# A change to a kernel

A Trainium2 kernel in Tile. Each change is traced through the code before it is run; then its result is given, and at the end why.

## The inputs

From the reference program:

~~~python
D_MODEL = 1024
BATCH = 1
SEQ = 128
DEPTH = 2
DEC_BATCH = 1
DEC_SEQ = 512
PAST_LEN = 128
GRID_W = 64
D_MIX = D_MODEL
A_HEADS = 4
A_QK = 64
A_V = 2 * A_QK
A_WIDTH = A_HEADS * A_V
B_HEADS = 4
B_DK = 64
B_DV = 64
B_WIDTH = B_HEADS * B_DV
B_QKV = B_HEADS * (2 * B_DK + B_DV)
C_HEADS = 4
C_DK = 64
C_DV = 64
C_KEYS = C_HEADS * C_DK
C_WIDTH = C_HEADS * C_DV
SHORT_CONV = 3
DELTA_CHUNK = 64
HGRN_CHUNK = 16
Q_BLOCK = 128
ROPE_BASE = 10000.0
D_FF = ((8 * D_MODEL // 3 + 255) // 256) * 256
ALPHA = (2 * DEPTH) ** 0.25
BETA_INIT = (8 * DEPTH) ** -0.25
LN_EPS = 1e-5
RMS_EPS = 1e-6
IN_SPLITS = (A_HEADS * 2 * A_QK, A_HEADS * 2 * A_QK, A_WIDTH,
             B_QKV, B_WIDTH, 2 * B_HEADS, 2 * B_HEADS,
             C_KEYS, 2 * C_KEYS, C_WIDTH, C_WIDTH)
D_IN = sum(IN_SPLITS)
kernel_name = 'hybrid_diff_delta_hgrn2_dit_step'
~~~

The reference program's inputs, by name, type and shape:

~~~text
x_prompt: float32 [1, 128, 1024]
x_sample: float32 [1, 512, 1024]
cache_attn_k: float32 [1, 2, 128, 4, 128]
cache_attn_v: float32 [1, 2, 128, 4, 128]
state_delta: float32 [1, 2, 2, 4, 64, 64]
state_hgrn: float32 [1, 2, 2, 4, 64, 64]
c: float32 [1, 1024]
c_ctx: float32 [1024]
w_mod: float32 [2, 1024, 6144]
b_mod: float32 [2, 6144]
w_in: float32 [2, 1024, 3856]
conv_w: float32 [2, 3, 768]
delta_a_log: float32 [2, 2, 4]
delta_dt_bias: float32 [2, 2, 4]
delta_norm: float32 [2, 64]
hgrn_lb: float32 [2, 2, 256]
hgrn_norm: float32 [2, 64]
diff_lambda: float32 [2, 4, 64]
diff_norm: float32 [2, 128]
w_out: float32 [2, 1024, 1024]
ln_g: float32 [2, 2, 1024]
ln_b: float32 [2, 2, 1024]
w_ffn_in: float32 [2, 1024, 5632]
w_ffn_out: float32 [2, 2816, 1024]
~~~

## The kernel

This version passes the check below. Parts that the changes do not touch are left out, as marked.

~~~python
import math
from contextlib import ExitStack
import numpy as np
import concourse.bass as bass
import concourse.tile as tile
from concourse import mybir
from concourse._compat import with_exitstack
F32 = mybir.dt.float32
F32R = mybir.dt.float32r
U8 = mybir.dt.uint8
AF = mybir.ActivationFunctionType
ALU = mybir.AluOpType
AX = mybir.AxisListType
PSUM = bass.MemoryType.PSUM
DRAM = bass.MemoryType.DRAM
P = 128
D = 1024
DEPTH = 2
NLAT = 512
NPRO = 128
NTOK = NLAT + NPRO
NT = NTOK // P
# ... lines 23 to 27 left out
HT = NTOK // 2
AH = 4
ALPHA = (2 * DEPTH) ** 0.25
LN_EPS = 1e-5
RMS_EPS = 1e-6
GRID_W = 64
C_AQ, C_AK, C_AV, C_BQKV, C_BG, C_CQ, C_CF, C_CI = 0, 512, 1024, 1536, 2304, 2576, 2832, 3344
NB = 272
# ... lines 36 to 42 stand in the diff
_CONST = {}
def _const_arrays():
    if _CONST:
        return _CONST["f"], _CONST["m"], _CONST["o"]
    r = np.arange(P)[:, None]
    t = np.arange(P)[None, :]
    same = (r // 64) == (t // 64)
    rc = r % 64
    tc = np.arange(64)[None, :]
    parts = {
        "ident": r == t,
        "sel": np.concatenate([r % 32 == 0, r % 32 == 1], 1),
        "bo": np.concatenate([r < 64, r >= 64], 1),
        "identc": rc == tc,
# ... lines 57 to 62 left out
        "mstr": np.concatenate([rc > tc, rc < tc], 1),
        "blk": (rc // 16) == (tc // 16),
        "tri": np.concatenate([((rc // 16) == (tc // 16)) & (rc > tc), ((rc // 16) == (tc // 16)) & (rc < tc)], 1),
        "eye": (r % 16) == np.arange(16)[None, :],
        "minc": np.concatenate([rc <= tc, rc >= tc], 1),
    }
    lv = []
    for b in (16, 32):
        blk = (rc // (2 * b)) == (tc // (2 * b))
        up_r, up_t = (rc // b) % 2, (tc // b) % 2
        lv += [blk & (up_r == 1) & (up_t == 0), blk & (up_r == 0) & (up_t == 1)]
    parts["lvl"] = np.concatenate(lv, 1)
    half, nf = 32, 16
# ... lines 76 to 78 left out
    pos = np.where((d < half)[:, None], (tok // GRID_W)[None, :], (tok % GRID_W)[None, :]).astype(np.float32)
    ang = pos * inv_freq[d % nf][:, None]
    sgn = np.where((d % half) < nf, -1.0, 1.0).astype(np.float32)[:, None]
    parts["cos"] = np.cos(ang)
    parts["sin"] = np.sin(ang) * sgn
    offs, cols, n = {}, [], 0
    for k, a in parts.items():
        a = np.ascontiguousarray(np.broadcast_to(a, (P, a.shape[1])).astype(np.float32))
# ... lines 87 to 93 stand in the diff
    return _CONST["f"], _CONST["m"], _CONST["o"]
@with_exitstack
def tile_trunk(
    ctx: ExitStack,
    tc: tile.TileContext,
    x_prompt, x_sample, cache_attn_k, cache_attn_v, state_delta, state_hgrn, c, c_ctx,
    w_mod, b_mod, w_in, conv_w, delta_a_log, delta_dt_bias, delta_norm, hgrn_lb, hgrn_norm,
    diff_lambda, diff_norm, w_out, ln_g, ln_b, w_ffn_in, w_ffn_out, constf, constm,
    y_prompt, y_sample, new_attn_k, new_attn_v, new_state_delta, new_state_hgrn,
):
# ... lines 104 to 106 left out
    cp = ctx.enter_context(tc.tile_pool(name="cp", bufs=1, side="left"))
    praw = ctx.enter_context(tc.tile_pool(name="praw", bufs=3, side="left"))
    phl = ctx.enter_context(tc.tile_pool(name="phl", bufs=4, side="left"))
    HL = {"seq": [(phl, "hl", 4)], "i": 0}
    dr = ctx.enter_context(tc.tile_pool(name="dr", bufs=1, space=DRAM))
    PS = {}
    psp = ctx.enter_context(tc.tile_pool(name="ps", bufs=1, space=PSUM))
# ... lines 114 to 120 left out
        PSQ["tiles"] = PSQ["pool"].__enter__()
# ... lines 122 to 127 left out
    def ps_next(cls, shape, name):
# ... lines 129 to 131 left out
        pair = t in ("Q", "R")
# ... lines 133 to 135 left out
        ps = (psp if t[0] == "P" else PSQ["tiles"]).tile(shape, F32, tag=f"ps_{t}", name=name)
# ... lines 137 to 139 left out
    def psS(cls, name):
        ps = ps_next(cls, [P, 512], name)
        return ps[:, 0, :] if len(ps.shape) == 3 else ps
    psum_banks(True)
    psum_phase(t=PP2 + RR, m=PP1, x=QQ)
    V, A, G, S = nc.vector, nc.scalar, nc.gpsimd, nc.sync
    def mm(out, lhsT, rhs, start=True, stop=True, **kw):
        nc.tensor.matmul(out, lhsT, rhs, start=start, stop=stop, **kw)
    def tt(eng, out, a, b, op):
        return eng.tensor_tensor(out, a, b, op)
    def bc(ap, axis, n):
        a = ap.unsqueeze(axis)
        sh = list(a.shape)
        sh[axis] = n
        return a.to_broadcast(sh)
    loaded = {}
    def load_consts(pool, first, last):
        names = list(offs)
        names = names[names.index(first):names.index(last) + 1]
        a, b = offs[first][0], offs[last][1]
        t = pool.tile([P, b - a], F32, tag=f"c_{first}", name=f"c_{first}")
# ... lines 161 to 163 left out
    def K(name):
        return loaded[name]
# ... lines 166 to 176 left out
    xT = xTp.tile([P, 2, KT, NTOK], F32R, name="xT0")
# ... lines 178 to 181 left out
    load_consts(cp, "ident", "identc")
    ident = K("ident")
    cm = cp.tile([P, KT, 32], F32, name="cm")
    G.memset(cm, 0.0)
    psc = psS("x", "ps_c")
    nc.tensor.transpose(psc[:, :2 * KT], crow, ident[:2 * KT, :2 * KT])
# ... lines 188 to 190 left out
    prow = cp.tile([NR, P], F32, tag="prow", name="prow")
# ... lines 192 to 196 left out
    pcol = cp.tile([P, NR], F32, name="pcol")
# ... lines 198 to 200 left out
    AFFINE = ((V, V), (G, G))
    SHARED = [(3, 3), 3]
    def raw_unit(src, kt, n):
        raw = praw.tile([P, 1024], F32, tag="raw", name="raw")
        rv = raw[:, :kt * n].rearrange("p (k n) -> p k n", k=kt)
        S.dma_start(rv, src)
# ... lines 207 to 213 left out
    def unit(src, kt, n):
        raw, _ = raw_unit(src, kt, n)
        seq = [x_ for x_ in HL["seq"] for _ in range(x_[2])]
        hp_, tag, n_ = seq[HL["i"] % len(seq)]
        hl = hp_.tile([P, 2, 1024], F32R, tag=tag, bufs=n_, name="hl")
        HL["i"] += 1
        with behind():
            A.copy(hl[:, 0, :kt * n], raw[:, :kt * n])
            tt(V, hl[:, 1, :kt * n], raw[:, :kt * n], hl[:, 0, :kt * n].bitcast(F32), ALU.subtract)
        return hl[:, :, :kt * n].rearrange("p x (k n) -> p x k n", k=kt)
    PASSES = ((0, 0), (0, 1), (1, 0))
    def gemm_Ts(us, xT, name):
        out = [[] for _ in us]
        for h in range(2):
            for j, u in enumerate(us):
                ps = psS("g", f"{name}_{j}_{h}")
                for k in range(KT):
                    for i, (wi, xi) in enumerate(PASSES):
                        mm(ps[:, :320], u[:, wi, k, :], xT[:, xi, k, h * 320:(h + 1) * 320],
# ... lines 233 to 237 left out
    def gemm_N(ps, n, aT, tau, units, first=True, last=True):
        tot = sum(len(ks) for _, ks in units)
        j = 0
        for u, ks in units:
            for i, k in enumerate(ks):
                for q, (wi, xi) in enumerate(PASSES):
                    mm(ps[:, :n], (aT(xi, k) if callable(aT) else aT[:, xi, k])[:, tau * P:(tau + 1) * P], u[:, wi, i, :],
# ... lines 245 to 250 left out
    def bg_units(l):
        return [(rowunit(w_in[l], k0, nk, C_BG, NB), list(range(k0, k0 + nk))) for k0, nk in ((0, 3), (3, 3), (6, 2))]
    xr = ip.tile([P, KT, NTOK], F32, name="xr")
# ... lines 254 to 260 left out
    def load_x(tau):
        xt = ip.tile([P, D], F32, tag="xt", bufs=5, name=f"xt{tau}")
        S.dma_start(xt, xin(0, tau))
        for ka in (0, 4):
            pv = psS("t", f"pti{tau}_{ka}").rearrange("p (b t) -> p b t", t=P)
            for k in range(4):
                nc.tensor.transpose(pv[:, k, :], xt[:, (ka + k) * P:(ka + k + 1) * P], ident)
            o = xr[:, ka:ka + 4, tau * P:(tau + 1) * P]
            if ka:
                V.tensor_copy(o, pv)
            else:
                A.copy(o, pv)
    def piece():
        g, i, pc = pieces.pop(0)
        ps = psS("m", f"psm0_{i}_{g}")
        for k in range(KT):
            mm(ps[32 * (k % 4):32 * (k % 4) + 32, :256], cm[:, k, :], pc[:, k, :], start=(k < 4), stop=(k >= 4))
        ms = ip.tile([P, 256], F32, tag="msi", bufs=2, name=f"msi{g}_{i}")
        V.tensor_copy(ms, ps[:, :256])
        pq = psS("x", f"pmc{g}_{i}")
        for hf in range(2):
            mm(pq[:, 2 * hf:2 * hf + 2], ms[:, hf * P:(hf + 1) * P], K("sel"))
        ks = slice(2 * g, 2 * g + 2)
        V.scalar_tensor_tensor(mcol[:, i, ks], pq[:, :4].rearrange("p (h j) -> p h j", j=2), float(i),
                               bc(bcol[:, i, ks], 2, 2), ALU.add, ALU.add)
        if i == 0:
            for k in range(2 * g, 2 * g + 2):
                for j, cs in enumerate((slice(0, NLAT), slice(NLAT, NTOK))):
# ... lines 289 to 294 left out
    ps0 = psS("x", "ps_par")
    nc.tensor.transpose(ps0[:, :NR], prow, ident[:NR, :NR])
# ... lines 297 to 303 left out
    load_x(4)
    bgu = None
    for g in range(1, 4):
        load_piece(g, 1)
        piece()
        load_piece(g, 0)
# ... lines 310 to 319 stand in the diff
    lbs = cp.tile([P, 2, 2], F32, name="lbs")
    tt(V, lbm, lbx[:, :, 0, :], lbx[:, :, 1, :], ALU.max)
    for l in range(DEPTH):
        tt(V, lbe[:, :, l, :], lbx[:, :, l, :], lbm, ALU.subtract)
    A.activation(lbe, lbe, AF.Exp)
    tt(V, lbs, lbe[:, :, 0, :], lbe[:, :, 1, :], ALU.add)
# ... lines 326 to 328 left out
    lbv = cp.tile([P, DEPTH, 2, 2], F32, name="lbv")
    lbi = cp.tile([P, DEPTH, 2, 2], F32, name="lbi")
# ... lines 331 to 335 left out
    onesj = cp.tile([P, 2, 32], F32, tag="prow", name="onesj")
# ... lines 337 to 339 left out
    nhalf = cp.tile([P, 8], F32, name="nhalf")
    G.memset(nhalf, -0.5)
    prm = []
    for l in range(DEPTH):
        d = {}
        lam_init = 0.8 - 0.6 * math.exp(-0.3 * l)
        dl = cp.tile([P, 2, 2, 64], F32, tag="dl", name=f"dl{l}")
        S.dma_start(dl.rearrange("p a b d -> p (a b d)"),
                    diff_lambda[l].rearrange("f d -> (f d)").partition_broadcast(P))
        pr = cp.tile([P, 2, 64], F32, tag="dlp", name=f"dlp{l}")
        tt(V, pr, dl[:, :, 0, :], dl[:, :, 1, :], ALU.mult)
        sm = cp.tile([P, 2], F32, tag="dls", name=f"dls{l}")
        V.tensor_reduce(sm, pr, axis=AX.X, op=ALU.add)
        A.activation(sm, sm, AF.Exp)
        d["nlam"] = cp.tile([P, 1], F32, name=f"nlam{l}")
        tt(V, d["nlam"], sm[:, 1:2], sm[:, 0:1], ALU.subtract)
        V.tensor_scalar_add(d["nlam"], d["nlam"], -lam_init)
        d["dn"] = cp.tile([P, P], F32, name=f"dn{l}")
        S.dma_start(d["dn"], diff_norm[l].partition_broadcast(P))
        V.tensor_scalar_mul(d["dn"], d["dn"], 1.0 - lam_init)
        for nm, src in (("bn", delta_norm), ("cn", hgrn_norm)):
            d[nm] = cp.tile([P, 64], F32, name=f"{nm}{l}")
            S.dma_start(d[nm], src[l].partition_broadcast(P))
        ga = cp.tile([P, 2, 2, 4], F32, tag="ga", name=f"ga{l}")
# ... lines 364 to 367 left out
        d["ea"] = cp.tile([P, 2, 2, 2], F32, name=f"ea{l}")
        d["dt"] = cp.tile([P, 2, 2, 2], F32, name=f"dt{l}")
        for nm, i in (("ea", 0), ("dt", 1)):
            V.tensor_copy(d[nm], ga[:, i].rearrange("p d (a e) -> p e d a", e=2))
# ... lines 372 to 375 left out
    xs2 = [dr.tile([NTOK, D], F32, name=f"xf_{l}") for l in range(DEPTH - 1)]
    osc = [dr.tile([NTOK, 256], F32, name=f"osc{l}") for l in range(DEPTH)]
    gsc = [dr.tile([NTOK, 512], F32, name=f"gsc{l}") for l in range(DEPTH)]
    vsc = [dr.tile([NTOK, 512], F32, name=f"vsc{l}") for l in range(DEPTH)]
    cqs = [dr.tile([256, NTOK], F32, name=f"cqs{l}") for l in range(DEPTH)]
    cfs = [dr.tile([512, NTOK], F32, name=f"cfs{l}") for l in range(DEPTH)]
    cis = [dr.tile([NTOK, 256], F32, name=f"cis{l}") for l in range(DEPTH)]
    qksc = [dr.tile([2, AH, P, NTOK], F32, name=f"qksc{l}") for l in range(DEPTH)]
    qkhi = [dr.tile([2, AH, P, NLAT], F32, name=f"qkhi{l}") for l in range(DEPTH)]
    bm = cp.tile([P, 256], F32, name="mbias")
    G.memset(bm, 0.0)
    QR = [slice(j, j + 97, 32) for j in range(2)]
    def modulation(l, vecs):
        for i in vecs:
# ... lines 390 to 392 left out
            ps = psS("m", f"psm{l}_{i}")
            for k in range(KT):
                raw, _ = raw_unit(w_mod[l][k * P:(k + 1) * P, i * D:(i + 1) * D].unsqueeze(1), 1, D)
                for g in range(4):
                    mm(ps[32 * g:32 * g + 32, :256], cm[:, k, :], raw[:, g * 256:(g + 1) * 256],
# ... lines 398 to 400 left out
            ms = cp.tile([P, 256], F32, tag="ms", name=f"ms{l}_{i}")
# ... lines 402 to 405 left out
    def rowload(pool, src, tag, t=None):
        if t is None:
            t = pool.tile([P, D], F32, tag=tag, bufs=1, name=tag)
        S.dma_start(t, src.partition_broadcast(P))
# ... lines 410 to 412 left out
    def to_T(src, xT, tau, name, groups=((0, 4), (4, 8)), k0=0, cls="t"):
        for ka, kb in groups:
            nk = kb - ka
            pv = psS(cls, f"{name}_{ka}")[:, :nk * P].rearrange("p (b t) -> p b t", t=P)
            for k in range(nk):
                nc.tensor.transpose(pv[:, k, :], src[:, (ka + k - k0) * P:(ka + k + 1 - k0) * P], ident)
            hi = xT[:, 0, ka:kb, tau * P:(tau + 1) * P]
            last = [A.copy(hi, pv),
                    tt(V, xT[:, 1, ka:kb, tau * P:(tau + 1) * P], pv, hi.bitcast(F32), ALU.subtract)]
        return last
    def affine(l, si, mi, ln, pool, tag, bufs):
# ... lines 424 to 426 left out
        for j in range(2):
            for k, src in enumerate((rows[0][j], rows[1][j], ln_g[ln], ln_b[ln])):
                S.dma_start(v[16 * j:16 * j + 16, k], src if k < 2 else src.rearrange("(q n) -> q n", n=64))
# ... lines 430 to 436 left out
    def affine_rows(pool, l, si, mi, pre=None):
        return [[rowload(pool, modvec(l, i, j), f"{nm}{j}", pre and pre[2 * j + k])
                 for k, (i, nm) in enumerate(((si, "sc"), (mi, "sh")))] for j in range(2)]
    def ln_next(pool, r, st, mv, rs, rows, xT, tau, name, into=None):
# ... lines 441 to 444 left out
        if tau < (SHARED[0][CUR[0]] if name[0] == "a" else SHARED[1]):
# ... lines 446 to 448 left out
            for hf in range(2):
                cs = slice(hf * 512, hf * 512 + 512)
# ... lines 451 to 458 left out
    def ln_rest(r, mv, rs, g, b, dst):
        eng = AFFINE
        V.scalar_tensor_tensor(rs[:, :, 1], mv[:, :, 0], -1.0, rs[:, :, 0], ALU.mult, ALU.mult)
        for tau in range(NT):
            A.activation(r[tau], r[tau], AF.Identity, scale=rs[:, tau, 0:1], bias=rs[:, tau, 1:2])
            em, ea = eng[tau % len(eng)]
# ... lines 465 to 467 left out
    def ln_last(r, st, mv, rs, g, b, tau, dst):
# ... lines 469 to 472 left out
        if n < D:
            V.scalar_tensor_tensor(rs[:, tau, 1:2], mv[:, tau, 0:1], -1.0, rs[:, tau, 0:1], ALU.mult, ALU.mult)
            A.activation(r[:, n:], r[:, n:], AF.Identity, scale=rs[:, tau, 0:1], bias=rs[:, tau, 1:2])
            tt(G, r[:, n:], r[:, n:], g[:, n:], ALU.mult)
            tt(G, r[:, n:], r[:, n:], b[:, n:], ALU.add)
            S.dma_start(dst[:, n:], r[:, n:])
# ... lines 479 to 559 stand in the diff
            x, nxt = X[tau], key_T(taus[i + 1]) if i + 1 < len(taus) else None
            ps = psS("h", f"pha{l}_{tau}")
            pa = ps[:, :256].rearrange("p (h v) -> p h v", v=64)
            for h in range(4):
# ... lines 564 to 570 stand in the diff
        sq = pool.tile([P, 4, 64], F32, tag="hn_sq", bufs=2 if gcol else 1, name=f"sq{name}")
        tt(G, sq, o, o, ALU.mult)
        ss = pool.tile([P, 4], F32, tag="hn_ss", bufs=2, name=f"ss{name}")
        V.tensor_reduce(ss, sq, axis=AX.X, op=ALU.add)
        V.tensor_scalar(ss, ss, 1.0 / 64, RMS_EPS, ALU.mult, ALU.add)
        tt(G, ss, ss, nhalf[:, 0:4], ALU.pow)
        gt = pool.tile([P, 4, 64], F32, tag="hn_g", bufs=2 if gcol else 1, name=f"g{name}")
        S.dma_start(gt.rearrange("p h d -> p (h d)"), gsc[l][tau * P:(tau + 1) * P, gcol:gcol + 256])
# ... lines 579 to 585 stand in the diff
            S.dma_start(Sst[0 if d == 0 else LT - 1][64 * d:64 * d + 64],
                        state_hgrn[0, l, d].rearrange("h k v -> k h v"))
        def out(tau):
            Q, _, _, aT, v = st[tau]
            ps = psS("h", f"pho{l}_{tau}")
            for h in range(4):
                hs = slice(h * 64, h * 64 + 64)
                if tau < LT:
                    mm(ps[:, hs], Q[:, h, :], Sst[tau][:, h, :], start=True, stop=False)
                mm(ps[:, hs], aT[:, h, :], v[:, hs], start=(tau == LT), stop=True)
            o = hp.tile([P, 4, 64], F32, tag="ho", bufs=3, name=f"ho{l}_{tau}")
            A.copy(o.rearrange("p h d -> p (h d)"), ps[:, :256])
            ready.append((head_norm_out(l, tau, o, 256, hp, f"h{l}_{tau}"), tau))
            turn(HKEEP[l])
        def turn(keep):
# ... lines 601 to 607 stand in the diff
        yield
        for i in range(LT - 1):
            for d in range(2):
                a = i if d == 0 else LT - 1 - i
                b = a + 1 if d == 0 else a - 1
                ds_ = slice(64 * d, 64 * d + 64)
                tt(V, Sst[b][ds_], Sst[a][ds_], bc(st[a][1][ds_], 2, 64), ALU.mult)
                tt(V, Sst[b][ds_], Sst[b][ds_], st[a][2][ds_], ALU.add)
        for tau in range(LT):
            out(tau)
            yield
        turn(0)
    def delta_prep_g(l, bb, dp):
        R = {}
# ... lines 622 to 628 left out
        tt(V, g, bb[:, :, 1, :], bc(prm[l]["dt"].rearrange("p e d a -> p (e d a)"), 1, NT), ALU.add)
# ... lines 630 to 632 left out
        A.activation(t1, t1, AF.Ln, bias=1.0)
        V.tensor_scalar_max(g, g, 0.0)
        tt(V, g, g, t1, ALU.add)
        tt(V, g, g, bc(prm[l]["ea"].rearrange("p e d a -> p (e d a)"), 1, NT), ALU.mult)
        R["g"] = g
        ps = psS("d1", f"pdc{l}")
        pc = ps[:, :4 * NT * 8].rearrange("p (k t j) -> p k t j", k=4, t=NT)
        g5 = g.rearrange("p t (e d a) -> p t e d a", e=2, d=2)
        for k, mats in enumerate((("le", "ge"), ("gt", "lt"))):
            for d in range(2):
                for e in range(2):
                    mm(pc[:, k].rearrange("p t (e d a) -> p t e d a", e=2, d=2)[:, :, e, d, :],
                       K(mats[d]), g5[:, :, e, d, :])
        for k in range(2):
            mm(pc[:, 2 + k], K(f"ch{k}"), g)
# ... lines 648 to 655 left out
    def delta_prep_n(l, cv, R, dp):
        ps = psS("d1", f"pds{l}")
        for tau in range(NT):
            tsl = slice(tau * P, (tau + 1) * P)
            sq = dp.tile([P, 4, P], F32, tag="t2k", bufs=6, name=f"dsq{l}_{tau}")
            A.activation(sq, cv[:, 0:4, tsl], AF.Square)
            for j in range(4):
                mm(ps[:, tau * 8 + 2 * j:tau * 8 + 2 * j + 2], sq[:, j, :], K("bo"))
# ... lines 664 to 671 left out
        A.activation(rn, rt, AF.Exp, scale=-0.5)
# ... lines 673 to 694 left out
    def delta_local(l, taus, cv, R, dp, st, done):
        T = {tau: {} for tau in taus}
        nu = 8 * len(taus)
        def t2k(name, tau):
            return dp.tile([P, 2, 2, 2, 64], F32, tag="t2k", bufs=6, name=f"{name}{l}_{tau}")
        def per_chunk(out, lhs, rhs):
            for j in range(8):
                for c_ in range(2):
                    cs = slice(64 * c_, 64 * c_ + 64)
                    mm(out[cs, j, :], lhs(j)[cs], rhs(j)[cs])
# ... lines 705 to 708 left out
        V.tensor_copy(WA, bc(K("eye"), 1, nu))
        def local(tau, Lc):
            x = T[tau]
            n_ = f"{l}_{tau}"
            gt_ = R["g"][:, tau].rearrange("p (e d a) -> p e d a", e=2, d=2)
            expo = []
            for nm, msk, mats in (("E", "mstr", ("le", "ge")), ("F", "minc", ("gt", "lt"))):
                gm = t2k("gm" + nm, tau)
                mk = K(msk).rearrange("p (d s) -> p d s", d=2)
                for e in range(2):
                    tt(G, gm[:, e], bc(mk, 2, 2), bc(gt_[:, e], 3, 64), ALU.mult)
                ps = psS("d1", f"pd{nm}{n_}")
                pv = ps.rearrange("p (e d x) -> p e d x", e=2, d=2)
                for d in range(2):
                    mm(pv[:, :, d, :], K(mats[d]), gm[:, :, d].rearrange("p e a s -> p e (a s)"))
                y = t2k("x" + nm, tau)
# ... lines 725 to 727 left out
            ps = psB("d2", f"pdkq{n_}")
            pv = ps[:, :, :256].rearrange("p e (a x s) -> p e a x s", a=2, x=2)
            for c_ in range(2):
                csl = slice(tau * P + 64 * c_, tau * P + 64 * c_ + 64)
                for a in range(2):
                    for e in range(2):
                        es = slice(64 * e, 64 * e + 64)
                        mm(pv[64 * c_:64 * c_ + 64, e, a], cv[es, 2 + a, csl], cv[es, a:a + 3:2, csl])
            tt(G, flat(E), flat(E), bc(R["sM"][:, tau], 2, 64), ALU.mult)
            M = st["u"][:, tau]
            mi = K("minc").rearrange("p (d s) -> p d s", d=2)
            AT = st["AT"]
            for e in range(2):
                tt(V, M[:, e], bc(pv[:, e, :, 1, :], 1, 2), E[:, e], ALU.mult)
                tt(G, ET[:, e], ET[:, e], bc(mi, 2, 2), ALU.mult)
                tt(V, AT[:, tau, e], bc(pv[:, e, :, 0, :], 1, 2), ET[:, e], ALU.mult)
            x["M"] = M
            i = taus.index(tau)
            L, Tm = scratch(tau), dp.tile([P, 2, 2, 64], F32, tag="dTm", bufs=1, name=f"dTm{l}_{tau}")
            for dst, d in ((Tm, 1), (L[:, :, 0], 0)):
                tri = K("tri")[:, 64 * d:64 * d + 64].unsqueeze(1).unsqueeze(1).to_broadcast([P, 2, 2, 64])
# ... lines 749 to 751 left out
            V.tensor_reduce(Lc[:, 8 * i:8 * i + 8], flat(L).rearrange("p j (b s) -> p j s b", s=16),
                            axis=AX.X, op=ALU.add)
        lv = K("lvl").rearrange("p (b d s) -> p b d s", b=2, d=2)
        for tau in taus:
# ... lines 756 to 758 left out
        for i in range(1, 15):
# ... lines 760 to 763 left out
            tt(V, rv, rv, bc(LcA[:, :, i], 2, i + 1), ALU.mult)
            tt(V, wv, wv, rv, ALU.subtract)
        for k in range(0, len(taus), 2):
            yield from delta_solve(l, taus[k:k + 2], taus, T, WA, cv, R, dp, st, t2k, per_chunk, scratch, lv)
            done.update(taus[k:k + 2])
    def delta_solve(l, taus, order, T, W, cv, R, dp, st, t2k, per_chunk, scratch, lv):
        for tau in taus:
            x = T[tau]
            i = order.index(tau)
            mb, M = t2k("mb", tau), x["M"]
            for e in range(2):
                tt(G, mb[:, e], M[:, e], bc(lv[:, 0], 2, 2), ALU.mult)
                tt(G, M[:, e], M[:, e], bc(lv[:, 1], 2, 2), ALU.mult)
            x["mb"] = [mb, M]
            W6, WT = scratch(tau), t2k("WT", tau)
            tt(V, flat(W6).rearrange("p j (b s) -> p j b s", s=16), bc(W[:, 8 * i:8 * i + 8], 2, 4),
               bc(K("blk").rearrange("p (b s) -> p b s", s=16), 1, 8), ALU.mult)
            V.transpose(flat1(WT), flat1(W6))
            x["X"], x["Z"] = (WT, W6), (W6, WT)
# ... lines 783 to 785 left out
        for b in range(2):
            for tau in taus:
                x = T[tau]
                ps = psS("d1", f"pdy{b}{l}_{tau}")
                pv = ps.rearrange("p (j s) -> p j s", s=64)
# ... lines 791 to 808 left out
        for tau in taus:
            x = T[tau]
            n_ = f"{l}_{tau}"
            X = of(x["X"])
# ... lines 813 to 816 left out
            kn = st["kn"]
# ... lines 818 to 820 left out
            kb, vb = t2k("kb", tau), t2k("vb", tau)
# ... lines 822 to 826 left out
            pv = ps.rearrange("p (j s) -> p j s", s=64)
# ... lines 828 to 840 left out
        ps = psB("dc", f"pdc{name}")
# ... lines 842 to 855 left out
        for d, (tau, c_, cs) in enumerate(where):
            eb = R["ebl"][cs, tau].rearrange("p (e d a) -> p e d a", e=2, d=2)[:, :, d, :]
            tt(G, kd[cs], st["kn"][cs, tau], bc(eb, 3, 64), ALU.mult)
        for d, (tau, c_, cs) in enumerate(where):
# ... lines 860 to 864 left out
        for d, (tau, c_, cs) in enumerate(where):
# ... lines 866 to 873 left out
    def delta_out(l, tau, cv, R, st, Sn, dp):
        n_ = f"{l}_{tau}"
        psv = psS("d1", f"pdav{n_}")
        pv = psv[:, :256].rearrange("p (e a s) -> p e a s", e=2, a=2)
# ... lines 878 to 885 left out
        ps = psB("d2", f"pdqs{n_}")
        pq = ps[:, :, :256].rearrange("p e (d a v) -> p e d a v", d=2, a=2)
        for c_ in range(2):
# ... lines 889 to 953 left out
        A.activation(junk, o, AF.Square, accum_out=sm[:, 0:1])
# ... lines 955 to 965 left out
    def softmax_pair(l, views, nk, ap_, name):
        nm = ap_.tile([P, 2], F32, tag="anm", bufs=4, name=f"anm{name}")
# ... lines 968 to 983 left out
    def attn_load_qk(l, h, cls):
# ... lines 985 to 1006 left out
        ps = psS(cls, f"pack{l}_{h}")
# ... lines 1008 to 1013 left out
        for m in range(2):
            for i in range(2):
                src = ps[hv[i], (i ^ m) * P:((i ^ m) + 1) * P]
# ... lines 1017 to 1020 left out
    def attn_load(l, h, ap_):
        n_ = f"{l}_{h}"
        qd, kd, kl, qp, kp = early_qk.pop((l, h), None) or attn_load_qk(l, h, "pt")
        vf = ap_.tile([P, NT + 1, P], F32, tag="avf", bufs=2, name=f"avf{n_}")
        hs = slice(h * P, (h + 1) * P)
# ... lines 1026 to 1028 left out
    def attention(l, h, ap_, got):
        n_ = f"{l}_{h}"
        qd, kd, kl, qp, kp, vf = got.pop(h)
        for qt in range(LT):
# ... lines 1033 to 1044 left out
            po = psS("po", f"pao{nn}")
# ... lines 1046 to 1059 left out
        ps = psB("as", f"pas{nn}")
# ... lines 1061 to 1064 left out
        ps = psS("pt", f"pat{nn}")
# ... lines 1066 to 1068 left out
        po = psS("po", f"pao{nn}")
# ... lines 1070 to 1073 left out
    def evac(z, ps, func, scale=1.0):
        for hf in range(2):
            A.activation(halves(z)[:, hf], ps[hf], func, scale=scale)
    def gate_out(l, src, nrm, tau, gcol, wp):
        gt = wp.tile([P, 4, 64], F32, tag="gt", bufs=1, name=f"gt{l}_{tau}_{gcol}")
        out = [A.activation(gt.rearrange("p h d -> p (h d)"), src, AF.Silu),
               tt(G, gt, gt, bc(nrm, 1, 4), ALU.mult)]
        S.dma_start(gsc[l][tau * P:(tau + 1) * P, gcol:gcol + 256], gt.rearrange("p h d -> p (h d)"))
        return out
    def proj_B(l, i, xT, cv, wp):
        ps = gemm_T(colunit(w_in[l], C_BQKV + i * P), xT, f"pbq{l}_{i}")
# ... lines 1085 to 1087 left out
        A.copy(cb[:, 1:321], ps[0])
        A.copy(cb[:, 321:513], ps[1][:, :192])
        A.copy(cb[:, 515:643], ps[1][:, 192:])
# ... lines 1091 to 1098 left out
    def proj_bg(l, us, xT, bb, wp):
        for tau in range(NT):
            ps = psS("n", f"pbg{l}_{tau}")
# ... lines 1102 to 1106 left out
    def proj_C(l, xT, wp):
        W = w_in[l]
        for i in range(4):
            ps = gemm_T(colunit(W, C_CF + i * P), xT, f"pcf{l}_{i}")
            d_, a_ = i // 2, i % 2
            z = wp.tile([P, NTOK], F32, tag="cb", bufs=2, name=f"cf{l}_{i}")
# ... lines 1113 to 1117 left out
        for tau in range(NT):
            ps = psS("n", f"pci{l}_{tau}")
            gemm_N(ps, 512, xT, tau, us)
            z = wp.tile([P, 256], F32, tag="ca", bufs=2, name=f"ci{l}_{tau}")
            A.copy(z, ps[:, :256])
# ... lines 1123 to 1126 left out
        for i in range(2):
            ps = gemm_T(colunit(W, C_CQ + i * P), xT, f"pcq{l}_{i}")
            z = wp.tile([P, NTOK], F32, tag="cb", bufs=2, name=f"cq{l}_{i}")
            evac(z, ps, AF.Silu)
            S.dma_start(cqs[l][i * P:(i + 1) * P, :], z)
            yield
    def proj_A(l, xT, wp):
        W = w_in[l]
        cosT, sinT = K("cos"), K("sin")
        swap = list(range(16, 32)) + list(range(16))
        for h in range(AH):
            for qk, c0, sc in ((0, C_AQ, 0.125), (1, C_AK, 1.0)):
                ps = gemm_T(colunit(W, c0 + h * P), xT, f"paq{l}_{h}_{qk}")
                z = wp.tile([P, NTOK], F32, tag="cb", bufs=2, name=f"az{l}_{h}_{qk}")
# ... lines 1141 to 1147 left out
                A.copy(zh, z[:, :NLAT])
# ... lines 1149 to 1153 left out
        for tau in range(NT):
            ps = psS("n", f"pav{l}_{tau}")
            gemm_N(ps, 512, xT, tau, us)
            avt = wp.tile([P, 512], F32, tag="ca", bufs=2, name=f"avt{l}_{tau}")
            A.copy(avt, ps)
# ... lines 1159 to 1162 left out
    def run(*gens):
        gens = list(gens)
        while gens:
            for g in list(gens):
# ... lines 1167 to 1173 left out
    for l in range(DEPTH):
# ... lines 1175 to 1178 left out
        cv = dp.tile([P, 6, NTOK], F32, name=f"cv{l}")
        bb = cp.tile([P, NT, 2, 8], F32, tag="bb", name=f"bb{l}")
        st_ = {
# ... lines 1182 to 1184 left out
            "kn": dp.tile([P, NT, 2, 2, 64], F32, name=f"dkn{l}"),
# ... lines 1186 to 1190 left out
        R = delta_prep_g(l, bb, dp)
# ... lines 1192 to 1201 left out
        def proj_rest():
# ... lines 1203 to 1205 left out
            yield from proj_A(l, xT, dp)
            yield from proj_C(l, xT, dp)
        def attn():
            got = {0: attn_load(l, 0, tp)}
            for h in range(AH):
                yield from attention(l, h, tp, got)
            flush(l, 0)
        def mods():
            yield from modulation(l, (3, 4, 2))
            yield
            affine(l, 4, 3, (l, 0), praw, "raw", 3)
            yield
            if l + 1 < DEPTH:
                yield from modulation(l + 1, (1,))
        def mods_late():
            yield from modulation(l, (5,))
            if l + 1 < DEPTH:
                yield from modulation(l + 1, (0,))
        held = {}
        def after_proj(rest):
            nonlocal tp
            close(xTc)
            held["T"], tp = pool(f"T{l}", sA)
            XT[0] = None
            held["f5"] = tp.tile([P, 4, NTOK], F32, name=f"hf{l}")
            for d in range(2):
                S.dma_start(held["f5"][64 * d:64 * d + 64],
                            cfs[l][d * 256:(d + 1) * 256, :].rearrange("(h j) t -> j h t", j=64))
            psum_phase(d1=["P2"], m=["P2b"], d2_dc_as=["Q", "R"], pt_po=PP1)
            return [(attn(), TURNS[l][5]), (wait(), 1, open_h)]
        def wait():
            for _ in range(TURNS[l][6]):
# ... lines 1238 to 1243 left out
        def delta_T():
            on = xT[:, 1, 2:4, :].bitcast(F32).rearrange("p k t -> p (k t)").rearrange("p (t c) -> p t c", c=256)
            S.dma_start(on, osc[l].rearrange("(t p) c -> p t c", p=P))
            yield
            for tau in range(NT):
                to_T(on[:, tau], xT, tau, f"ptd{l}_{tau}", ((4, 6),), 4, "h")
                yield
        def open_h(rest):
            nonlocal xT, xTc
            close(ec)
            close(dc)
# ... lines 1255 to 1268 stand in the diff
        loc, chn = delta(l, cv, R, st_, db, da)
        run((loc, TURNS[l][0], after_delta), (chn, TURNS[l][1], after_delta), (proj_rest(), TURNS[l][2], after_proj))
        close(held["T"])
        close(held["H"])
        psum_banks(True)
        psum_phase(n=QQ + RR + PP1[:1], m=PP1[1:], t=PP2)
        rc, rp = pool(f"R{l}", "right")
        r = [rp.tile([P, D], F32, name=f"r{l}_{tau}") for tau in range(NT)]
        st = [rp.tile([P, 2, 6], F32, name=f"st{l}_{tau}") for tau in range(NT)]
# ... lines 1278 to 1281 left out
        hx, hxp = pool(f"hx{l}", "left")
# ... lines 1283 to 1289 left out
        pre = [lp.tile([P, D], F32, tag=t_, name=f"{t_}{l}") for t_ in ("sc0", "sh0", "sc1", "sh1")]
        gm = [lp.tile([P, D], F32, name=f"gm{l}_{j}") for j in range(2)]
        def residual(ps, gate, x, rt, nh, stt):
            cs = slice(nh * 512, (nh + 1) * 512)
# ... lines 1294 to 1297 left out
        def ffn_T(src, tau, name):
            n0 = max(0, min(P, HT - tau * P))
            a, b = tau * P + n0 - HT, tau * P + P - HT
            for ka in (0, 4):
                pv = psS("t", f"{name}_{ka}").rearrange("p (b t) -> p b t", t=P)
                for k in range(4):
                    nc.tensor.transpose(pv[:, k, :], src[:, (ka + k) * P:(ka + k + 1) * P], ident)
                if n0 < P and ka == 0:
                    last = [A.copy(fA[:, :, a:b], pv[:, :, n0:])]
                n = P if ka else n0
                if n:
                    hi = xT[:, 0, ka:ka + 4, tau * P:tau * P + n]
                    last = [A.copy(hi, pv[:, :, :n]),
                            tt(V, xT[:, 1, ka:ka + 4, tau * P:tau * P + n], pv[:, :, :n], hi.bitcast(F32), ALU.subtract)]
                if n0 < P and ka:
                    last[1] = tt(V, fS[:, :, a:b], fA[:, :, a:b], pv[:, :, n0:], ALU.add)
            return last
        def ffn_sums(a, b):
# ... lines 1316 to 1318 left out
            def two(src, hi, lo):
                A.copy(hi, src)
                tt(V, lo, src, hi.bitcast(F32), ALU.subtract)
# ... lines 1322 to 1334 left out
        for tau in range(1, NT):
# ... lines 1336 to 1340 left out
        pss = [psS("n", f"pop{l}_0_{tau}") for tau in range(NT)]
        us0 = [(rowunit(w_out[l], 2 * i, 2, 0, 512), [2 * i, 2 * i + 1]) for i in (2, 3, 0, 1)]
        for tau in range(NT):
            gemm_N(pss[tau], 512, xT, tau, us0[:2], last=False)
        for tau in range(NT):
# ... lines 1346 to 1350 left out
        def in_two(raw, n, tile_):
            with behind():
                A.copy(tile_[:, 0, :n], raw)
# ... lines 1354 to 1365 left out
        for tau in range(NT):
            for _ in range(2):
                next(late_m, 0)
            ps = psS("n", f"pop{l}_1_{tau}")
# ... lines 1370 to 1379 left out
        ha = fp.tile([P, 2, 4, NTOK], F32R, name=f"ha{l}")
# ... lines 1381 to 1386 left out
        def prod(ps, w, k0, x, start=True):
            for k in range(4):
                for i, (wi, xi) in enumerate(PASSES):
                    mm(ps[:, :HT], w[:, wi, (k0 + k) * P:(k0 + k + 1) * P], XQ[x](xi, k),
                       start=(start and k == 0 and i == 0), stop=(k == 3 and i == 2), skip_group_check=not start)
        part_a = {}
        def pair_a(f):
# ... lines 1394 to 1396 left out
            a_ = psS("g", f"pfa{l}_{f}")
# ... lines 1398 to 1400 left out
            else:
                s1 = fp.tile([P, HT], F32, tag="s1", bufs=2, name=f"s1_{l}_{f}")
                sg = fp.tile([P, NTOK], F32, tag="sg", bufs=2, name=f"sg{l}_{f}")
            A.copy(s1, a_[:, :HT])
# ... lines 1405 to 1407 left out
        def pair_b(f, kh):
# ... lines 1409 to 1422 left out
            c_ = psS("g", f"pfc{l}_{f}")
            prod(c_, w_t12, 0, "s1")
            b_ = psS("g", f"pfb{l}_{f}")
# ... lines 1426 to 1428 left out
            up = fp.tile([P, HT], F32, tag="up", bufs=1, name=f"up_{l}_{f}")
            tt(V, u2, b_[:, :HT], s1, ALU.add)
            tt(V, u4, c_[:, :HT], u2, ALU.add)
            d_ = psS("g", f"pfd{l}_{f}")
            prod(d_, w_u, 0, "s3")
            tt(V, u4, d_[:, :HT], u4, ALU.add)
            prod(c_, w_u, 4, "s4", start=False)
            tt(V, up, c_[:, :HT], u2, ALU.add)
            def out(hf, other):
                cs = slice(hf * HT, hf * HT + HT)
                tt(V, sg[:, cs], sg[:, cs], other, ALU.mult)
                A.copy(h_(0, kh)[:, cs], sg[:, cs])
                return tt(V, h_(1, kh)[:, cs], sg[:, cs], h_(0, kh)[:, cs].bitcast(F32), ALU.subtract)
            out(0, up)
# ... lines 1443 to 1545 left out
~~~

## The check

Each version is built for the chip and then run in the instruction-level simulator with its race detector on. The run must end, and the outputs must be finite and agree with the reference within bounds. A version can fail by a data race, a semaphore race, a deadlock, NaN or inf, wrong values, a read of memory that it has not written, or a refusal by the build. The simulator fills memory that was never written with NaN and refuses most reads of bytes that still belong to an earlier tile. Tile gives a tile its slot at its first write; tiles of one tag take their slots in the order in which the code first writes them, while other ready work may be reordered; a deadlock over slots is found when the kernel is built.

## Change 1, to the kernel above

~~~diff
--- before.py
+++ after.py
@@ -36,7 +36,6 @@
 AHEAD = 4
 FF_PARTS = ((0, 4), (4, 8), (8, 12), (12, 16), (16, 18), (18, 22))
 TURNS = ((2, 2, 1, 2, 1, 1, 4), (2, 2, 1, 2, 1, 1, 4))
-NQ2 = (3, 2)
 LATE = (2, 2)
 HKEEP = (1, 0)
 PRE = (1, 1)
@@ -87,7 +86,10 @@
         offs[k] = (n, n + a.shape[1])
         n += a.shape[1]
         cols.append(a)
-    m = [((rc // (2 * b)) == (tc // (2 * b))) & ((rc // b) != (tc // b)) for b in (1, 2, 4, 8, 16, 32)]
+    m = []
+    for b in (1, 2, 4, 8, 16, 32):
+        blk = (rc // (2 * b)) == (tc // (2 * b))
+        m += [blk & (rc // b < tc // b), blk & (rc // b > tc // b)]
     _CONST["f"] = np.concatenate(cols, 1)
     _CONST["m"] = np.concatenate(m, 1).astype(np.float32)
     _CONST["o"] = offs
@@ -310,10 +312,12 @@
         piece()
     piece()
     close(ic)
-    hmask = cp.tile([P, 6 * 64], U8, name="hmask")
-    hmf = cp.tile([P, 6 * 64], F32, tag="dl", name="hmf")
-    S.dma_start(hmf, constm)
-    V.tensor_copy(hmask, hmf)
+    hmask = cp.tile([P, 12 * 64], U8, name="hmask")
+    for i in range(3):
+        cs_ = slice(256 * i, 256 * i + 256)
+        hmf = cp.tile([P, 256], F32, tag="dl", name=f"hmf{i}")
+        S.dma_start(hmf, constm[:, cs_])
+        V.tensor_copy(hmask[:, cs_], hmf)
     lbx = pcol[:, 36:44].rearrange("p (d l b) -> p d l b", d=2, l=DEPTH)
     lbm = cp.tile([P, 2, 2], F32, name="lbm")
     lbe = cp.tile([P, 2, DEPTH, 2], F32, name="lbe")
@@ -479,81 +483,88 @@
         V.scalar_tensor_tensor(r[:, :n], r[:, :n], mv[:, tau, 0:1], g[:, :n], ALU.subtract, ALU.mult)
         V.scalar_tensor_tensor(r[:, :n], r[:, :n], rs[:, tau, 0:1], b[:, :n], ALU.mult, ALU.add)
         S.dma_start(dst[:, :n], r[:, :n])
-    def hgrn_local(l, taus, hp, st, hqm, f5):
+    def hgrn_local(l, taus, hp, st, f5):
         X = {}
-        q5 = hp.tile([P, 4, NTOK], F32, name=f"hq{l}")
+        x5 = hp.tile([P, 4, NTOK], F32, name=f"hx{l}")
+        y5 = hp.tile([P, 4, NTOK], F32, name=f"hy{l}")
         v5 = hp.tile([P, NT, 256], F32, name=f"hv{l}")
-        for d in range(2):
-            ds_ = slice(64 * d, 64 * d + 64)
-            S.dma_start(q5[ds_], cqs[l].rearrange("(h j) t -> j h t", j=64))
+        LO, HI = slice(0, 64), slice(64, 128)
+        for sl, t5 in ((LO, x5), (HI, x5), (HI, y5)):
+            S.dma_start(t5[sl], cqs[l].rearrange("(h j) t -> j h t", j=64))
         S.dma_start(v5, cis[l].rearrange("(t p) c -> p t c", p=P))
         for tau in taus:
             tsl = slice(tau * P, (tau + 1) * P)
             n_ = f"{l}_{tau}"
-            q, f, v = q5[:, :, tsl], f5[:, :, tsl], v5[:, tau]
-            Kr = hp.tile([P, 4, P], F32, tag="hK", bufs=NT, name=f"hK{n_}")
+            x, y, f, v = x5[:, :, tsl], y5[:, :, tsl], f5[:, :, tsl], v5[:, tau]
             T = hp.tile([P, 4, P], F32, tag="hT", bufs=NT, name=f"hT{n_}")
             aD = hp.tile([P, 4, 64], F32, tag="haD", bufs=NT, name=f"haD{n_}")
-            X[tau] = dict(q=q, f=f, v=v, Q=q, K=Kr, T=T, aD=aD, Tv=f, To=0)
-        def diag(x, rhs, nm):
-            ps = psS("h", nm)
+            X[tau] = dict(x=x, y=y, f=f, v=v, kq=((y[LO], x[LO]), (x[HI], y[HI])), T=T, aD=aD, Tv=f, To=0)
+        def chunks():
+            for h in range(4):
+                for d in range(2):
+                    for c_ in range(2):
+                        yield h, d, c_, slice(64 * c_, 64 * c_ + 64)
+        for tau in taus:
+            x = X[tau]
+            f, (kf, qf), (kb, qb) = x["f"], *x["kq"]
+            kt = hp.tile([P, 4, P], F32, tag="hk0", bufs=2, name=f"hk0{l}_{tau}")
+            V.tensor_scalar(kt, f, -1.0, 1.0, ALU.mult, ALU.add)
+            ps = psS("h", f"ph0_{l}_{tau}")
             pv = ps[:, :256].rearrange("p (h t) -> p h t", t=64)
             for h in range(4):
                 for c_ in range(2):
                     cs = slice(64 * c_, 64 * c_ + 64)
-                    mm(pv[cs, h, :], x["K"][:, h, cs], rhs[:, h, cs])
-            return pv
-        for tau in taus:
-            x = X[tau]
-            V.tensor_scalar(x["K"], x["f"], -1.0, 1.0, ALU.mult, ALU.add)
-            tt(V, x["aD"], diag(x, x["q"], f"ph0_{l}_{tau}"), bc(K("identc"), 1, 4), ALU.mult)
-            tt(G, x["Q"], x["q"], x["f"], ALU.mult)
+                    mm(pv[cs, h, :], kt[:, h, cs], x["x"][:, h, cs])
+            for k, sl in ((kf, LO), (kb, HI)):
+                A.copy(k, kt[sl])
+            tt(V, x["aD"], pv, bc(K("identc"), 1, 4), ALU.mult)
+            for q, sl in ((qf, LO), (qb, HI)):
+                tt(G, q, q, f[sl], ALU.mult)
         yield
         for i, n in enumerate((1, 2, 4, 8, 16, 32, 64)):
             nb = P // (2 * n)
             for tau in taus:
                 x = X[tau]
-                Q, Kr, T, Tv = x["Q"], x["K"], x["T"], x["Tv"]
-                def half(ap, d, u):
-                    return ap[64 * d:64 * d + 64].rearrange("p h (b u n) -> p h b u n", u=2, n=n)[:, :, :, u, :]
+                T, Tv = x["T"], x["Tv"]
                 if n < 64:
-                    Qm = hqm[i][tau % len(hqm[i])]
+                    pv = [psS("h", f"ph{n}_{d}_{l}_{tau}")[:, :256].rearrange("p (h t) -> p h t", t=64) for d in range(2)]
+                    for h, d, c_, cs in chunks():
+                        k, q = x["kq"][d]
+                        mm(pv[d][cs, h, :], k[:, h, cs], q[:, h, cs])
                     for d in range(2):
-                        A.copy(half(Qm, d, 1 - d), half(Q, d, 1 - d))
-                    V.copy_predicated(x["aD"], bc(hmask[:, i * 64:(i + 1) * 64], 1, 4),
-                                      diag(x, Qm, f"ph{n}_{l}_{tau}"))
+                        V.copy_predicated(x["aD"], bc(hmask[:, (2 * i + d) * 64:(2 * i + d + 1) * 64], 1, 4), pv[d])
                 else:
                     aT = x["f"]
                     x["aT"] = aT
-                    ps = psS("h", f"ph{n}_{l}_{tau}")
-                    po = ps[:, :256].rearrange("p (h t) -> p h t", t=64)
+                    po = psS("h", f"ph{n}_{l}_{tau}")[:, :256].rearrange("p (h t) -> p h t", t=64)
                     for h in range(4):
                         for c_ in range(2):
                             cs, co = slice(64 * c_, 64 * c_ + 64), slice(64 - 64 * c_, 128 - 64 * c_)
-                            mm(po[cs, h, :], Kr[cs, h, cs], Q[cs, h, co])
+                            k, q = x["kq"][c_]
+                            mm(po[cs, h, :], k[:, h, cs], q[:, h, co])
                     for c_ in range(2):
                         cs, co = slice(64 * c_, 64 * c_ + 64), slice(64 - 64 * c_, 128 - 64 * c_)
                         A.copy(aT[cs, :, cs], x["aD"][cs])
                         A.copy(aT[cs, :, co], po[cs])
-                for d in range(2):
-                    up, lo = 1 - d, d
-                    def tb(u):
-                        y = Tv[64 * d:64 * d + 64].rearrange("p h (b u) -> p h b u", u=2)[:, :, :, u]
-                        return y.unsqueeze(3).to_broadcast([64, 4, nb, n])
-                    tt(V, half(Q, d, up), half(Q, d, up), tb(lo), ALU.mult)
-                    tt(G, half(Kr, d, lo), half(Kr, d, lo), tb(up), ALU.mult)
+                Tp = Tv.rearrange("p h (b u) -> p h b u", u=2)
+                def scaled(eng, ap, u):
+                    y = ap.rearrange("p h (b u n) -> p h b u n", u=2, n=n)[:, :, :, u, :]
+                    tt(eng, y, y, Tp[:, :, :, 1 - u].unsqueeze(3).to_broadcast([P, 4, nb, n]), ALU.mult)
+                scaled(G if tau % 2 else V, x["x"], 1)
+                scaled(G, x["y"], 0)
                 Tn = T[:, :, x["To"]:x["To"] + nb]
-                Tp = Tv.rearrange("p h (b u) -> p h b u", u=2)
                 tt(G, Tn, Tp[:, :, :, 0], Tp[:, :, :, 1], ALU.mult)
                 x["Tv"], x["To"] = Tn, x["To"] + nb
             yield
         def key_T(tau):
-            ps = psS("h", f"phk{l}_{tau}")
-            pk = ps.rearrange("p (j t) -> p j t", t=P)
-            for h in range(4):
-                nc.tensor.transpose(pk[:, h, :], X[tau]["K"][:, h, :], ident)
+            x = X[tau]
             kn = hp.tile([P, 4, P], F32, tag="hkn", bufs=2, name=f"hkn{l}_{tau}")
-            A.copy(kn, pk)
+            for src, sl in ((x["y"], LO), (x["x"], HI)):
+                pk = psS("h", f"phk{sl.start}_{l}_{tau}").rearrange("p (j t) -> p j t", t=P)
+                for h in range(4):
+                    nc.tensor.transpose(pk[:, h, :], src[:, h, :], ident)
+                A.copy(kn[:, :, sl], pk[:, :, sl])
+            A.copy(x["x"][HI], x["y"][HI])
             return kn
         kn = key_T(taus[0])
         for i, tau in enumerate(taus):
@@ -564,7 +575,7 @@
                 mm(pa[:, h, :], kn[:, h, :], x["v"][:, h * 64:h * 64 + 64])
             Ab = x["T"][:, :, 0:64]
             A.copy(Ab, pa)
-            st[tau] = (x["Q"], x["Tv"][:, :, 0], Ab, x["aT"], x["v"])
+            st[tau] = (x["x"], x["Tv"][:, :, 0], Ab, x["aT"], x["v"])
             kn = nxt
         yield
     def head_norm_out(l, tau, o, gcol, pool, name):
@@ -579,7 +590,7 @@
         tt(V, o, o, bc(ss, 2, 64), ALU.mult)
         tt(G, o, o, gt, ALU.mult)
         return o.rearrange("p h d -> p (h d)")
-    def hgrn(l, hp, hqm, xT, f5):
+    def hgrn(l, hp, xT, f5):
         ready = []
         st, Sst = {}, [hp.tile([P, 4, 64], F32, name=f"hS{l}_{t}") for t in range(LT)]
         for d in range(2):
@@ -601,7 +612,7 @@
             while len(ready) > keep:
                 o, tau = ready.pop(0)
                 to_T(o, xT, tau, f"pth{l}_{tau}", ((6, 8),), 6, "h")
-        yield from hgrn_local(l, list(range(NT)), hp, st, hqm, f5)
+        yield from hgrn_local(l, list(range(NT)), hp, st, f5)
         for d in range(2):
             S.dma_start(new_state_hgrn[0, l, d].rearrange("h k v -> k h v"), st[LT][2][64 * d:64 * d + 64])
         out(LT)
@@ -1255,14 +1266,9 @@
             xTc, xTp = pool(f"xT_{l + 1}", sB)
             xT = XT[0] = xTp.tile([P, 2, KT, NTOK], F32R, name=f"xT{l + 1}")
             held["H"], hp = pool(f"H{l}", sB)
-            hqm = [[hp.tile([P, 4, P], F32, name=f"hqm{l}_{i}_{j}") for j in range(2 if i < NQ2[l] else 1)]
-                   for i in range(6)]
-            for t_ in hqm:
-                for q_ in t_:
-                    G.memset(q_, 0.0)
             psum_banks(True)
             psum_phase(**{"as": ["Q"], "m": ["R1"], "h": PP2 + ["R2"], "pt_po": PP1})
-            return [(mods(), TURNS[l][3]), (hgrn(l, hp, hqm, xT, held["f5"]), TURNS[l][4]), (delta_T(), 1)]
+            return [(mods(), TURNS[l][3]), (hgrn(l, hp, xT, held["f5"]), TURNS[l][4]), (delta_T(), 1)]
         tp, over = None, []
         psum_banks(False)
         psum_phase(g_n=PP1, d1=PP2, d2=["Q"], dc=["R"])
~~~

### Trace

1. The hunks, in order.
- `NQ2` is removed.
- `m` grows from 6 to 12 masks of 64 columns, so `constm` becomes [128, 768].
- `hmask` becomes [P, 768] U8, filled through three `hmf{i}` tiles of tag "dl".
- `hgrn_local`: `q5` and the `hK` tiles give way to `x5`, `y5` and `kt` (tag "hk0", bufs 2). Level matmuls become K=64 and write two PSUM tiles of class "h". `key_T` transposes both tensors.
- `st[tau][0]` becomes `x["x"]`.
- `hgrn` and `open_h` lose `hqm` and its memsets.

2. Removed names. `NQ2` appears only in the removed `hqm` line among the printed lines. The removed memsets wrote only the `hqm` tiles, which go too. If `constm` is sized from `_const_arrays`, slices 0:256, 256:512, 512:768 fit. The caller is left out.

3. Tag "dl". `hmf0..2` are 256 floats, as is `dl{l}` (2·2·64). With one slot, each load waits for the previous copy's release; those copies depend on nothing later. All 768 mask columns are written before the largest read, (2·5+1+1)·64 = 768.

4. Who writes `x5` and `y5`? The DMAs fill `x5[LO]`, `x5[HI]`, `y5[HI]` with q. `y5[LO]` is written per tau by `A.copy(k, kt[sl])` with `kf = y[LO]`; its first read is the level-1 matmul, after the `yield`. All five tau are covered. The layout: x = (qf, kb), y = (kf, qb).

5. Diagonal stage. `mm(pv[cs, h, :], kt[:, h, cs], x["x"][:, h, cs])` reads x as (q, q) over 128 partitions, equal to the old `diag(x, x["q"])`. The overwrites `A.copy(kb, kt[HI])` and `tt(G, qf, qf, f[LO])` are traced afterwards, so Tile holds them behind those reads. The GpSimd products start both inputs on the same partition (0 or 64) and read data written by DMA.

6. Scaling. Old: d=0 scales Q half 1 by T[0] and K half 0 by T[1]; d=1 scales Q half 0 by T[1] and K half 1 by T[0]. New `scaled(x, 1)` multiplies half 1 of qf and kb by `Tp[..., 0]`; `scaled(y, 0)` multiplies half 0 of kf and qb by `Tp[..., 1]`. All four agree. Each GpSimd core touches only its own partitions here. At n=64, `Tv` is `T[:, :, 124:126]`, nb=1; `Tn` lands in column 126, clear of `Ab` at 0:64.

7. Is `f` alive when `aT = x["f"]` overwrites it? `Tv=f` holds only at n=1; by n=64 it points into `T`. Closed.

8. Masks. Partition is the key s, column the query t. Old, n=1: `Qm` kept forward q in the upper half and backward q in the lower half, so entries with t upper came from d=0, which is s//b < t//b. New mask 2i+0 is `rc // b < tc // b` with `pv[0]`, mask 2i+1 the reverse with `pv[1]`. At i=5, b=32: columns 640:704 and 704:768. The same entries get the same values.

9. Level matmul operands. d=0 uses y[LO], x[LO]: both start at partition 0, row tile 0. d=1 uses x[HI], y[HI]: both start at 64, row tile 64. The output start `cs` gives the column tile. The Trainium skill, "TensorE: Matmul & The Clock Gate", requires tile position to match these starts, which holds.

10. Can two row tiles hit one bank? `chunks()` runs h=0: (d0,c0), (d0,c1), (d1,c0), (d1,c1), then h=1. The Trainium skill, "PSUM — Partial Sum Buffer", says unordered TensorE writes from different row tiles of one tiling mode into one bank and quadrant collide. Here d=0 writes `pv[0]` and d=1 writes `pv[1]`, separate tiles. Both stay live until their `copy_predicated`, and two live tiles do not share a bank when tags differ. Class "h" is `PP2 + ["R2"]`, three entries, so consecutive calls rotate: tau 0 takes entries a, b; tau 1 takes c, a; tau 2 takes b, c. A reused tag waits for the release of the earlier tile, which follows its VectorE read, so a bank changing row tile is separated by a semaphore.

11. A doubt stays: the body of `ps_next` and the content of `PP2` are left out, including `pair = t in ("Q", "R")`. The printed `psS` returns `ps[:, 0, :]` for a pair tile, so each call is its own tile. Had two calls shared one slot, (d1,c0) would wait for a release needing the h=3 matmuls traced behind it, which Tile may reorder ahead of it. The old `key_T`/`pha` sequence never held two at once, so it proves nothing; three entries in the class is what the printed lines give.

12. Interleaving with `delta_T`, also class "h". Within a level no `yield` falls between the two allocations and their reads, so every tile is written and read before the generator hands over. No slot cycle forms.

13. Written-bits. Each level matmul has `start=True, stop=True`; nothing accumulates, and cleared bits leave data readable. Each `pv[d]` gets all 128 partitions by 256 columns written before its read.

14. n=64. c_=0: kf[:, h, 0:64] with qf[:, h, 64:128] into partitions 0..63; c_=1: kb[:, h, 64:128] with qb[:, h, 0:64] into 64..127. These are the old `Kr[cs, h, cs]`, `Q[cs, h, co]`. Two row tiles share the bank but write quadrants 0-1 against 2-3, never the same quadrant.

15. `key_T`. Transposing y gives kf in columns 0:64, copied to `kn[:, :, LO]`; transposing x gives kb in columns 64:128, copied to `kn[:, :, HI]`. All of y is written, so no NaN enters the transposes. `A.copy(x["x"][HI], x["y"][HI])` follows the x transposes in trace order and leaves x = (qf, qb), the old `Q` that `out` reads. `key_T` runs once per tau: tau 0 first, tau 4 at i=3. `kn` keeps two slots; kn2 is written after the `pha` matmuls of tau 0 were traced.

16. Tag "hk0": kt for tau 2 waits for tau 0's matmuls and copies, all traced earlier. Space in `hp`: added `y5` 10 KiB and `kt` 4 KiB; removed `hK` 10 KiB and `hqm` 18 or 16 KiB. It shrinks. In `cp`, `hmask` gains 384 bytes while "dl" drops from 1536 to 1024.

17. Weighing. The arithmetic matches term by term, every new read has a writer, and space falls. The riskiest new access is the alternating row-tile matmul `mm(pv[d][cs, h, :], ...)`; it is closed by `pv = [psS("h", ...) for d in range(2)]`, one PSUM tile per row tile. The forecast is a pass.

Verdict before the run: it passes the check (chance of passing: 80 in 100).

### Result

The version passed the check. It also gave the right result on a Trainium2 chip.

## Why change 1 passed

A near version failed with a data race:

~~~text
PsumBankConflict: PSUM bank conflict (core 0): PE WRITE(ph0_0_0_4295) and the earlier PE WRITE(ph0_0_0_4295) both use PSUM bank 0, partitions 0-31, and nothing orders them: the earlier instruction is PE instruction #2361 and engine PE is only synchronized with PE instructions through #2360. PSUM collision: two Tensor Engine matmuls from different row tiles (stationary operands at SBUF partitions 0 and 64, tiling mode 64x64) write the same PSUM bank quadrant (partitions 0-63 and 0-63) without ordering. The PE array runs different row tiles of one tiling mode concurrently; on trn2 this is NRT error 1004 (PSUM_COLLISION) at 4 or more fp32 columns per matmul and silently wrong sums at 1-2 column [cut]
~~~

From that version to this one (the hunks that bear on the fault; 2 others are left out):

~~~diff
--- before.py
+++ after.py
@@ -490,5 +490,5 @@
         v5 = hp.tile([P, NT, 256], F32, name=f"hv{l}")
         LO, HI = slice(0, 64), slice(64, 128)
-        for sl, t5 in ((LO, x5), (HI, y5)):
+        for sl, t5 in ((LO, x5), (HI, x5), (HI, y5)):
             S.dma_start(t5[sl], cqs[l].rearrange("(h j) t -> j h t", j=64))
         S.dma_start(v5, cis[l].rearrange("(t p) c -> p t c", p=P))
@@ -508,6 +508,6 @@
             x = X[tau]
             f, (kf, qf), (kb, qb) = x["f"], *x["kq"]
-            for k, sl in ((kf, LO), (kb, HI)):
-                V.tensor_scalar(k, f[sl], -1.0, 1.0, ALU.mult, ALU.add)
+            kt = hp.tile([P, 4, P], F32, tag="hk0", bufs=2, name=f"hk0{l}_{tau}")
+            V.tensor_scalar(kt, f, -1.0, 1.0, ALU.mult, ALU.add)
             ps = psS("h", f"ph0_{l}_{tau}")
             pv = ps[:, :256].rearrange("p (h t) -> p h t", t=64)
@@ -515,6 +515,7 @@
                 for c_ in range(2):
                     cs = slice(64 * c_, 64 * c_ + 64)
-                    for d, (k, q) in enumerate(x["kq"]):
-                        mm(pv[cs, h, :], k[:, h, cs], q[:, h, cs], start=(d == 0), stop=(d == 1))
+                    mm(pv[cs, h, :], kt[:, h, cs], x["x"][:, h, cs])
+            for k, sl in ((kf, LO), (kb, HI)):
+                A.copy(k, kt[sl])
             tt(V, x["aD"], pv, bc(K("identc"), 1, 4), ALU.mult)
             for q, sl in ((qf, LO), (qb, HI)):
@@ -526,16 +527,15 @@
                 x = X[tau]
                 T, Tv = x["T"], x["Tv"]
-                ps = psS("h", f"ph{n}_{l}_{tau}")
                 if n < 64:
-                    pv = ps.rearrange("p (d h t) -> p d h t", d=2, t=64)
+                    pv = [psS("h", f"ph{n}_{d}_{l}_{tau}")[:, :256].rearrange("p (h t) -> p h t", t=64) for d in range(2)]
                     for h, d, c_, cs in chunks():
                         k, q = x["kq"][d]
-                        mm(pv[cs, d, h, :], k[:, h, cs], q[:, h, cs])
+                        mm(pv[d][cs, h, :], k[:, h, cs], q[:, h, cs])
                     for d in range(2):
-                        V.copy_predicated(x["aD"], bc(hmask[:, (2 * i + d) * 64:(2 * i + d + 1) * 64], 1, 4), pv[:, d])
+                        V.copy_predicated(x["aD"], bc(hmask[:, (2 * i + d) * 64:(2 * i + d + 1) * 64], 1, 4), pv[d])
                 else:
                     aT = x["f"]
                     x["aT"] = aT
-                    po = ps[:, :256].rearrange("p (h t) -> p h t", t=64)
+                    po = psS("h", f"ph{n}_{l}_{tau}")[:, :256].rearrange("p (h t) -> p h t", t=64)
                     for h in range(4):
                         for c_ in range(2):
@@ -558,11 +558,12 @@
             yield
         def key_T(tau):
-            ps = psS("h", f"phk{l}_{tau}")
-            pk = ps.rearrange("p (j t) -> p j t", t=P)
-            for d, sl in enumerate((LO, HI)):
+            x = X[tau]
+            kn = hp.tile([P, 4, P], F32, tag="hkn", bufs=2, name=f"hkn{l}_{tau}")
+            for src, sl in ((x["y"], LO), (x["x"], HI)):
+                pk = psS("h", f"phk{sl.start}_{l}_{tau}").rearrange("p (j t) -> p j t", t=P)
                 for h in range(4):
-                    nc.tensor.transpose(pk[:, h, sl], X[tau]["kq"][d][0][:, h, :], ident[sl, sl])
-            kn = hp.tile([P, 4, P], F32, tag="hkn", bufs=2, name=f"hkn{l}_{tau}")
-            A.copy(kn, pk)
+                    nc.tensor.transpose(pk[:, h, :], src[:, h, :], ident)
+                A.copy(kn[:, :, sl], pk[:, :, sl])
+            A.copy(x["x"][HI], x["y"][HI])
             return kn
         kn = key_T(taus[0])
@@ -602,6 +603,5 @@
                 hs = slice(h * 64, h * 64 + 64)
                 if tau < LT:
-                    for d in range(2):
-                        mm(ps[:, hs], Q[d][:, h, :], Sst[tau][64 * d:64 * d + 64, h, :], start=(d == 0), stop=False)
+                    mm(ps[:, hs], Q[:, h, :], Sst[tau][:, h, :], start=True, stop=False)
                 mm(ps[:, hs], aT[:, h, :], v[:, hs], start=(tau == LT), stop=True)
             o = hp.tile([P, 4, 64], F32, tag="ho", bufs=3, name=f"ho{l}_{tau}")
~~~

The deciding rule is in the message, and the Trainium skill, "PSUM — Partial Sum Buffer", agrees: unordered TensorE writes from different row tiles of one tiling mode into one bank and quadrant collide. The change splits keys and queries into `LO` and `HI` halves, so every matmul on a half risks this.

The message names `ph0_0_0`, the diagonal tile `f"ph0_{l}_{tau}"`. The near version ran `for d, (k, q) in enumerate(x["kq"])` and accumulated both into `pv[cs, h, :]`: stationary operands at partitions 0 and 64, both writing partitions 0-63 at `c_=0`, 64 columns each. This version loads q into `x5[HI]` too and issues one 128-partition matmul, `mm(pv[cs, h, :], kt[:, h, cs], x["x"][:, h, cs])`, so no second row tile exists.

The same pattern is closed three more times, each a likely later conflict in the near version (not run past the first). The level matmuls get one PSUM tile per `d`. `key_T` transposes whole 128-partition tensors with the full `ident`. `out` keeps one `Q` over 128 partitions, rebuilt by `A.copy(x["x"][HI], x["y"][HI])`.

At n=64 two row tiles do share `po`, as in the original kernel; `po[cs, h, :]` puts them on partitions 0-63 and 64-127, different quadrants. The skill's AWS quote forbids the shared bank outright; its measurement names bank and quadrant.

The trace in hindsight. The forecast was right. Step 10 decided it, with the right rule. One detail is false: step 11 counts `pair = t in ("Q", "R")` among the left-out lines, but that line is printed. It does not touch the forecast.

Step 17 ranked the level matmul as riskiest; the near run failed earlier, at the diagonal stage. Step 5 noted "over 128 partitions" there but checked only values and ordering, not row tiles. Step 15 likewise passed over the row-tile question for the transposes.

Steps 10 and 11 rested on left-out lines: `ps_next` is printed only in part and the definition of `PP2` not at all, so "three entries" and the a, b, c rotation were a guess. Step 2 rested on the unseen caller. The pass settles that the two `pv` tiles raise no bank conflict or slot deadlock and that `constm` fits; it does not confirm the count.

To carry over. When a change splits a matmul or transpose into 64-partition halves starting at 0 and 64, check every such site for two row tiles writing one PSUM bank and quadrant, accumulation pairs included. One full 128-partition instruction, or one PSUM tile per row tile, is what kept each newly split site clean here; at n=64 it is the different quadrants.
